# A change to a kernel

A Trainium2 kernel in raw Bass. Each change is traced through the code before it is run; then its result is given, and at the end why.

## The inputs

From the reference program:

~~~python
D_MODEL = 1024
BATCH = 1
SEQ = 512
DEPTH = 2
F_WIDTH = D_MODEL
F_GROUP_DIM = 128
F_GROUPS = F_WIDTH // F_GROUP_DIM
RET_HEADS = 4
RET_DK = D_MODEL // RET_HEADS
RET_DV = D_MODEL // RET_HEADS
RET_QK = RET_HEADS * RET_DK
RET_V = RET_HEADS * RET_DV
CHUNK = 128
ROPE_BASE = 10000.0
DECAY_OFFSET_FWD = 0.0
DECAY_OFFSET_BWD = 0.5
D_FF = 2816
CONV_WIDTH = 3
N_MOD = 6
EPS = 1e-6
IN_SIZES = (F_WIDTH, RET_QK, RET_QK, RET_V, RET_V, D_MODEL, D_MODEL)
D_IN = F_WIDTH + 2 * RET_QK + 2 * RET_V + 2 * D_MODEL
DEPTH_2 = 1
CTX_LEN = 256
GRID_W = 64
N_MOD_2 = 9
M_HEADS = 4
M_HD = 128
M_W = M_HEADS * M_HD
CONV_W = 3
POOL_WINDOWS = (2, 4, 8, 16)
POOL_GROUPS = len(POOL_WINDOWS)
POOL_W = 512
POOL_GW = POOL_W // POOL_GROUPS
MIX_W = M_W + POOL_W
M_COLS = 3 * M_W + 4 * M_HEADS
IN_COLS = M_COLS + POOL_W
_drawn_inputs = setup_inputs
def setup_inputs(seed=0):
    out = dict(first_inputs(seed))
    for name, value in second_inputs(seed + 1).items():
        if name != "x":
            out[name + "_2"] = value
    return out
def setup_inputs(seed=0):
    import zlib
    import numpy as np
    out = dict(_drawn_inputs(seed))
    spreads = {}
    factors = {'norm1_g': 6.387,
     'norm2_g': 5.009,
     'conv_b': 5.343,
     'conv_b_2': 3.691,
     'i_bias_2': 8.0,
     'head_norm_2': 4.978}
    for name, (base, spread) in spreads.items():
        noise = np.random.default_rng([zlib.crc32(name.encode()), seed]).standard_normal(out[name].shape)
        drawn = base * np.exp(spread * noise) if base else spread * noise
        out[name] = __import__('jax').numpy.asarray(drawn.astype(out[name].dtype))
    for name, factor in factors.items():
        out[name] = (out[name] * factor).astype(out[name].dtype)
    return out
~~~

## The kernel

This version passes the check below. Parts that the changes do not touch are left out, as marked.

~~~python
from contextlib import ExitStack
import numpy as np
import concourse.bass as bass
from concourse import mybir
F32 = mybir.dt.float32
F32R = mybir.dt.float32r
ALU = mybir.AluOpType
ACT = mybir.ActivationFunctionType
S = 512
C = 256
D = 1024
DT = 8
FF = 2816
NH = 4
EPS = 1e-6
GATE_ROWS = 36
NS = 4
NW = 3
AHEAD = 2
NSLOT = 18
# ... lines 21 to 28 left out
MODS = [("ada", 0, v, t) for t in range(8) for v in (1, 0)] + \
# ... lines 30 to 37 left out
        self.upto = {}
class Signal:
    def __init__(self, name, sem, plan, step=1):
        self.name, self.sem, self.step, self.n = name, sem, step, 0
# ... lines 42 to 44 left out
    def up(self, *names):
        self.n += self.step
        for name in names:
            self.value[name] = self.n
        return self.step
    def at(self, name):
        return 1 if self.dry else self.value[name]
class Lane:
# ... lines 53 to 55 left out
    def wait_ge(self, signal, *name):
        value = signal.at(name)
        if self.passed.get(signal.name, 0) < value:
            self.passed[signal.name] = value
            self.e.wait_ge(signal.sem, value)
class Ring:
    def __init__(self, name, size, plan):
        self.size, self.n = size, 0
        self.freed = [None] * size
        self.place = {} if plan.dry else plan.places[name]
        plan.places[name] = self.place
    def wait(self, lane, i):
        if self.freed[i] is not None:
            signal, was = self.freed[i]
            lane.wait_ge(signal, *was)
    def hand(self, i, signal, *freed):
        self.freed[i] = (signal, freed)
    def take(self, lane, name, signal, *freed):
        i = self.n % self.size
        self.n += 1
        self.wait(lane, i)
# ... lines 77 to 82 stand in the diff
    def before(self, *name):
        return self.place[name][1] if name in self.place else None
class Walk:
    def __init__(self, load=None, work=None):
        self.load, self.work = load, work
        self.n, self.d, self.done = 16, 0, {("ada", 0, 0), ("ada", 0, 1)}
        self.whole = True
        self.behind = []
        self.pace, self.ticks = (1, 1), 0
    @staticmethod
    def vectors(m):
        which, l, v, t = MODS[m]
        return 2 if which == "mod" and v < 6 else 1
    def half_step(self):
# ... lines 97 to 104 left out
        if d == 1:
            self.n += 1
            which, l, v, t = MODS[m]
            if t == 7:
                self.done.add((which, l, v))
    def step(self):
        for _ in range(2 if self.d == 0 else 1):
            self.half_step()
# ... lines 113 to 115 left out
    def tick(self):
        if self.whole and self.n < len(MODS) and self.vectors(self.n) == 1:
            self.step()
        else:
            self.half_step()
        self.ticks += 1
        some, of = self.pace
        if self.ticks * some // of > (self.ticks - 1) * some // of:
            self.advance()
    def advance(self):
        if self.behind and next(self.behind[0], "over") == "over":
            self.behind.pop(0)
    def drain(self):
        while self.behind:
            self.advance()
def program(nc, ws, wm, xT, cT, params, cond, consts, sel_d, out, plan):
    dry, chunks, upto = plan.dry, plan.chunks, plan.upto
    signals = {}
    ctx = ExitStack()
    with ctx:
        def signal(name, step=1):
# ... lines 137 to 140 left out
        mm = signal("mm")
        whi, hi, ev, sq = (signal(n) for n in ("whi", "hi", "ev", "sq"))
        wlo, lo, dv, ssq, modv = (signal(n) for n in ("wlo", "lo", "dv", "ssq", "modv"))
# ... lines 144 to 147 left out
        par_in, cond_in, idn_in, dft_in, c_in, rope_in, sel_in, mask_in, stored = (
# ... lines 149 to 152 left out
        HH = sb("HH", [128, DT, S], F32R)
        HL = sb("HL", [128, DT, S], F32R)
        GH = sb("GH", [128, NSLOT, S], F32R)
        GL = sb("GL", [128, NSLOT, S], F32R)
# ... lines 157 to 163 left out
        MOD = sb("MOD", [128, 2, 48])
# ... lines 165 to 169 left out
        IDN = sb("IDN", [128, 128])
# ... lines 171 to 174 left out
        TAB = sb("TAB", [128, 2048])
        MASK = TAB[:, 0:896]
        ROPE = [TAB[:, 896:1408], TAB[:, 1408:1920]]
        SEL = TAB[0:GATE_ROWS, 0:1024]
# ... lines 179 to 186 left out
        GC = sb("GC", [128, 10, GATE_ROWS])
# ... lines 188 to 191 left out
        GT = sb("GT", [GATE_ROWS, 4, 768])
        T0, T1, T2, T3 = (GT[:, i, :] for i in range(4))
        DR = GT[0:2, 2, 0:S]
        UH, UL = GHf[:, 0:3072], GLf[:, 0:3072]
        PS = [ctx.enter_context(nc.psum_tensor(f"ps{i}", [128, S], F32)) for i in range(8)]
        STAT, DEN = PS[6], PS[7]
        banks = Ring("banks", 6, plan)
        sa = Ring("sa", 4, plan)
        sd = Ring("sd", 3, plan)
        sw = Ring("sw", 5, plan)
        sn = Ring("sn", 2, plan)
        def SA(*name):
            return SCR[:, sa.of(*name), :]
# ... lines 205 to 210 left out
        def bank(*name):
            return PS[banks.of(*name)]
        def par(name, i, n=1):
            return PAR[:, PCOLS[name] + i:PCOLS[name] + i + n]
        def slot(i, n=S):
            return GH[:, i, 0:n], GL[:, i, 0:n]
        def hx(k, n=S):
            return HH[:, k, 0:n], HL[:, k, 0:n]
        def hc(k):
            a = (k % 2) * 256
            return GH[:, 14 + k // 2, a:a + 256], GL[:, 14 + k // 2, a:a + 256]
# ... lines 222 to 277 left out
        def tensor(e):
            pe = Lane(e)
            cur = {"n": -1, "used": 8}
            def block(*specs):
                if cur["used"] + len(specs) > 8:
                    cur["n"] += 1
                    cur["used"] = 0
                    if dry:
                        chunks.append([])
                    pe.wait_ge(wlo, "w", cur["n"])
                if dry:
                    chunks[cur["n"]].extend(specs)
                a = cur["used"] * 128
                cur["used"] += len(specs)
                b = cur["used"] * 128
                return WH[:, cur["n"] % NW, a:b], WL[:, cur["n"] % NW, a:b]
            def close():
                cur["used"] = 8
            def mm3(o, wh, wl, mh, ml, start, stop):
                e.matmul(o, wh, mh, start=start, stop=False)
                e.matmul(o, wh, ml, start=False, stop=False)
                return e.matmul(o, wl, mh, start=False, stop=stop)
            def ended(inst, *names):
                inst.then_inc(mm.sem, mm.up(*names, ("w", cur["n"])))
                for name in names:
                    upto[name] = cur["n"]
            def done(inst, *names):
                inst.then_inc(mm.sem, mm.up(*names))
                for name in names:
                    upto[name] = cur["n"]
            def take_bank(name, freed_by, *freed):
                return PS[banks.take(pe, name, freed_by, *freed)]
            def lin(name, nk, spec, mov, o, ready=None, bg=True):
                for k in range(nk):
                    if ready:
                        pe.wait_ge(lo, *ready(k))
                    wh, wl = block(spec(k))
                    inst = mm3(o, wh, wl, *mov(k), k == 0, k == nk - 1)
                    if k == nk - 1:
                        ended(inst, name)
                    elif cur["used"] == 8:
                        ended(inst)
                if bg:
                    walk.tick()
# ... lines 322 to 364 left out
            def stat_free():
                if stat["free"]:
                    s, name = stat["free"]
                    pe.wait_ge(s, *name)
# ... lines 369 to 536 left out
                def up(c):
                    p = take_bank(("up", l, c), dv, "up", l, c)
                    lin(("up", l, c), 8, lambda k: ("ffn_up", l, k * 128, c * 128), hx, p[:, :])
# ... lines 540 to 597 left out
            def swiglu(who, f, half, n, mov, ready):
                for jj in range(11):
# ... lines 600 to 605 left out
                             [p0[:, 0:n], p1[:, 0:n]], ready)
                    else:
# ... lines 608 to 615 stand in the diff
                        lambda k: slot(k, n), p[:, 0:n], lambda k: ("shid", who, half, k))
            token_mix(0)
# ... lines 618 to 624 left out
            walk.drain()
# ... lines 626 to 630 left out
            walk.behind.append(x_norms())
            swiglu("c", 0, 1, C, hc, None)
# ... lines 633 to 648 stand in the diff
                for k in range(8):
                    wh, wl = block(("w_in2", 0, k * 128, h * 128))
                    mm3(px[:, :], wh, wl, *hx(k), k == 0, k == 7)
                    inst = mm3(pc[:, 0:C], wh, wl, *hc(k), k == 0, k == 7)
                    if k == 7:
                        ended(inst, ("ux", h), ("uc", h))
# ... lines 655 to 682 stand in the diff
                for c in range(4):
                    inst = mm3(pu[c][:, :], HH[:, k, c * 128:c * 128 + 128], HL[:, k, c * 128:c * 128 + 128], wh, wl, k == 0, k == 7)
                if k == 7:
# ... lines 686 to 729 stand in the diff
                if n < 2:
                    banks.wait(pe, 4 + n % 2)
                elif SCORE_OF[n - 2][0] == "qk":
                    pe.wait_ge(lo, *SCORE_OF[n - 2])
                else:
                    pe.wait_ge(dv, *SCORE_OF[n - 2], 1)
                return PS[4 + n % 2]
            def q_and_k(h, which, P):
                a0 = h * 768
                if which < 2:
                    qk_w["wk"] = block(("w_q" if which == 0 else "w_k", h, 0, 0))
                n, cols = (S, slice(a0 + 256, a0 + 768)) if which < 2 else (C, slice(a0, a0 + 256))
                ended(mm3(P[:, 0:n], *qk_w["wk"], UH[:, cols], UL[:, cols], True, True), ("qk", h, which))
            def scores(h, c):
                P = score_bank("sc", h, c)
                if c == 0:
                    pe.wait_ge(lo, "qk", h, 2)
                done(mm3(P[:, :], *keys(h, c), *slot(12), True, True), ("sc", h, c))
            def sums(h, c):
                if c == 0:
                    if h < 2:
                        for d in range(2):
                            banks.wait(pe, 2 * h + d)
# ... lines 753 to 783 left out
            def normalize(h, d):
                pe.wait_ge(dv, "dinv", h)
                stat_free()
                for t in range(4):
# ... lines 788 to 798 stand in the diff
                    scores(h, c + 1)
                    if c < 2 and h:
                        normalize(h - 1, c)
                    elif 2 <= c < 4 and more:
# ... lines 803 to 821 left out
            def early_tile(nn):
# ... lines 823 to 827 left out
                for k in (0, 1, 2, 4, 5, 6, 7):
                    pe.wait_ge(lo, *(("po", k - 4) if k > 3 else ("mix", k)))
                    wh, wl = block(("w_out2", 0, k * 128, nn * 128))
# ... lines 831 to 841 left out
            for nn in range(4):
                pe.wait_ge(lo, "mix", 3)
                wh, wl = block(("w_out2", 0, 3 * 128, nn * 128))
# ... lines 845 to 862 left out
        def scalar(e):
            act = Lane(e)
            at = {"w": 0}
            def weights(name=None, ahead=AHEAD):
                want = -1 if name is None else upto.get(name, -1)
                while at["w"] <= min(want + ahead, len(chunks) - 1):
                    i = at["w"]
                    src, wh, _ = low_stage(i)
                    act.wait_ge(landed[i % NS], "w", i)
                    if i >= NW:
                        act.wait_ge(mm, "w", i - NW)
                    e.activation(wh, src, ACT.Copy).then_inc(whi.sem, whi.up(("w", i)))
                    at["w"] += 1
# ... lines 876 to 887 left out
            def high(dst, src, *name, **more):
                e.activation(dst, src, ACT.Identity if "bias" in more else ACT.Copy, **more).then_inc(hi.sem, hi.up(name))
# ... lines 890 to 1055 left out
            def conv_ffn(l):
# ... lines 1057 to 1064 left out
                for half in range(2):
                    for jj in range(11):
# ... lines 1067 to 1070 left out
                        for c in (j0, 22 + j0):
# ... lines 1072 to 1076 left out
                            e.activation(T, bank("up", l, c)[:, :], ACT.Identity, scale=par("cw", (l * 3 + 1) * 44 + c),
                                         bias=par("cb", l * 44 + c)).then_inc(ev.sem, ev.up(("up", l, c)))
# ... lines 1079 to 1133 left out
            def swiglu(who, f, half, n, zt):
                for jj in range(11):
# ... lines 1136 to 1140 left out
                    e.activation(T, bank("sa", who, half, jj)[:, 0:n], ACT.Silu).then_inc(ev.sem, ev.up(("sa", who, half, jj)))
                    if not pair:
                        weights(("sb", who, half, jj))
                        walk.tick()
# ... lines 1145 to 1152 stand in the diff
                    act.wait_ge(mm, "sd", who, half, nn)
                    if half == 0:
                        if who == "c" and nn == 0:
                            act.wait_ge(modv, "m", len(MODS) - 1)
                        e.activation(zt(nn), bank("sd", who, 0, nn)[:, 0:n], ACT.Copy).then_inc(ev.sem, ev.up(("sd", who, 0, nn)))
                    else:
                        act.wait_ge(dv, "sd", who, 1, nn)
# ... lines 1160 to 1176 left out
            walk.drain()
            swiglu("x", 0, 0, S, zx)
            swiglu("x", 0, 1, S, zx)
            def x_norms():
                yield from ada_out(0, 0, S, xx, (1, 0))
                act.wait_ge(mm, "sb", "x", 1, 10)
                yield from ada_norm(1, 0, S, hx)
            walk.behind.append(x_norms())
            swiglu("c", 0, 1, C, zc)
            def context_norms():
# ... lines 1187 to 1202 stand in the diff
                    T = take((name, h), lo, "u", h, part)[:, 0:n]
                    act.wait_ge(mm, "uc", h)
                    e.activation(T, bank(name, h)[:, 0:n], ACT.Identity, scale=par("cw2", 4 + h),
# ... lines 1206 to 1249 stand in the diff
                e.activation(maximum(h, d), STAT[:, :], ACT.Copy).then_inc(ev.sem, ev.up(("mx", h, d)))
            def q_and_k(h, which, P):
                weights(("qk", h, which))
                act.wait_ge(mm, "qk", h, which)
# ... lines 1254 to 1263 left out
            def score_bank(*name):
                return PS[4 + SCORES[name] % 2]
            def exponents(h, c):
                for d in range(2):
# ... lines 1268 to 1270 left out
                    src = maximum(h, d)[:, a:b]
# ... lines 1272 to 1294 left out
            def denominators(h):
# ... lines 1296 to 1298 left out
                e.activation(DR, DEN[0:2, :], ACT.Abs).then_inc(ev.sem, ev.up(("den", h)))
            for i in range(2):
                sn.hand(i, lo, "u", NH - 1, 1)
            def normalize(h, d):
                act.wait_ge(mm, "nb", h, d)
                T = SCR[:, 5 + sn.take(act, ("dn", h, d), *((lo, "mix", h) if d == 0 else (dv, "hh", h))), :]
                e.activation(T, STAT[:, :], ACT.Copy).then_inc(ev.sem, ev.up(("nb", h, d)))
                if d:
                    act.wait_ge(dv, "hh", h)
                    act.wait_ge(mm, "ss", ("hn", h - 1) if h else ("an", 1, 1))
                    e.activation(SSQ[:, :], SN("dn", h, 0), ACT.Square).then_inc(sq.sem, sq.up(("hn", h)))
# ... lines 1310 to 1320 stand in the diff
                    exponents(h, c + 1)
                    weigh(h, c)
# ... lines 1323 to 1361 left out
        def vector(e):
            dve = Lane(e)
            at = {"w": 0}
            def weights(name=None, ahead=AHEAD):
                want = -1 if name is None else upto.get(name, -1)
                while at["w"] <= min(want + ahead, len(chunks) - 1):
                    i = at["w"]
                    src, wh, wl = low_stage(i)
                    dve.wait_ge(whi, "w", i)
                    e.tensor_tensor(wl, src, wh.bitcast(F32), ALU.subtract).then_inc(wlo.sem, wlo.up(("w", i)))
                    at["w"] += 1
            def mod_work(m, d):
                which, l, v, t = MODS[m]
# ... lines 1375 to 1377 left out
                if which == "ada":
                    dve.wait_ge(ev, "silu")
                    bias, res = par("adab", l * 48 + v * 8 + t), MOD[:, l, v * 8 + t:v * 8 + t + 1]
                else:
                    dve.wait_ge(ev, "cond", d)
                    bias, res = par("bmod", v * 16 + 2 * t + d), MOD2[:, v * 8 + t, d:d + 1]
# ... lines 1384 to 1398 left out
            def made(inst, *name):
                inst.then_inc(dv.sem, dv.up(name))
            def take(name, freed_by, *freed):
                return SCR[:, 4 + sd.take(dve, name, freed_by, *freed), :]
            def low(dst, src, high_part, *name):
                dve.wait_ge(hi, *name)
                e.tensor_tensor(dst, src, high_part.bitcast(F32), ALU.subtract).then_inc(lo.sem, lo.up(name))
            def low_of(dst, src, high_part, scalar, op, *name):
                dve.wait_ge(hi, *name)
                e.scalar_tensor_tensor(out=dst, in0=src, scalar=scalar, in1=high_part.bitcast(F32), op0=op,
                                       op1=ALU.subtract).then_inc(lo.sem, lo.up(name))
# ... lines 1410 to 1443 left out
            def token_mix(l):
# ... lines 1445 to 1539 left out
                def part_a(h):
                    for w in range(2):
# ... lines 1542 to 1546 left out
                        for half in range(2):
                            A = take(("ropeA", l, h, w, half), lo, "qk", l, h, w, half)
# ... lines 1549 to 1630 left out
            def conv_ffn(l):
# ... lines 1632 to 1643 left out
                for half in range(2):
                    for jj in range(11):
# ... lines 1646 to 1660 left out
                        A, B = SA("up", l, j0), SA("up", l, 22 + j0)
# ... lines 1662 to 1734 left out
            def swiglu(who, f, half, n, zt):
                for jj in range(11):
# ... lines 1737 to 1739 left out
                    if not pair:
                        weights(("sb", who, half, jj))
                        walk.tick()
                    T = SA("sa", who, half, jj)[:, 0:n]
                    dve.wait_ge(mm, "sb", who, half, jj)
# ... lines 1745 to 1752 stand in the diff
                    if half:
                        z = zt(nn)
                        dve.wait_ge(mm, "sd", who, 1, nn)
                        dve.wait_ge(ev, "sd", who, 0, nn)
                        made(e.tensor_tensor(z, bank("sd", who, 1, nn)[:, 0:n], z, ALU.add), "sd", who, 1, nn)
# ... lines 1758 to 1767 left out
            dve.wait_ge(par_in, "par")
# ... lines 1769 to 1776 left out
            walk.drain()
            swiglu("x", 0, 0, S, zx)
            swiglu("x", 0, 1, S, zx)
            def x_norms():
                yield from ada_out(0, 0, 0.5, S, zx, xx, (1, 0))
                yield from ada_norm(1, 0, S, xx, hx)
            walk.behind.append(x_norms())
            swiglu("c", 0, 1, C, zc)
# ... lines 1785 to 1813 stand in the diff
            for T, base in ((T0, 0), (T1, 64)):
                for p, c0, n in ((px, 256, S), (pc, 0, C)):
                    e.tensor_copy(T[0:32, c0:c0 + n], p[base:base + 32, 0:n])
                    inst = e.tensor_copy(T[32:36, c0:c0 + n],
                                         p[base + 32:base + 36, n - 1::-1] if n == S else p[base + 32:base + 36, C - 1::-1])
# ... lines 1819 to 1862 stand in the diff
                return SCR[:, sw.take(dve, name, freed_by, *freed), :]
            def q_and_k(h, which, P):
                weights(("qk", h, which))
                if which < 2:
                    n, dst = S, slot(12 + which)
                else:
                    n, dst = C, (UH[:, h * 768:h * 768 + 256], UL[:, h * 768:h * 768 + 256])
                if which:
                    low_of(dst[1], P[:, 0:n], dst[0], 128.0 ** -0.5, ALU.mult, "qk", h, which)
                else:
                    low(dst[1], P[:, 0:n], dst[0], "qk", h, which)
            def score_bank(*name):
                return PS[4 + SCORES[name] % 2]
            def exponents(h, c):
                for d in range(2):
# ... lines 1878 to 1880 left out
                    if c >= 2:
                        dd = slice(0, 128) if d == 0 else slice(n - 128, n)
                        dve.wait_ge(ev, "mx", h, d)
                        dve.wait_ge(dv, "gct")
                        dve.wait_ge(sel_in, "sel")
# ... lines 1886 to 1895 left out
            def denominators(h):
                dve.wait_ge(ev, "fc")
# ... lines 1898 to 1904 left out
            def normalize(h, d):
# ... lines 1906 to 1909 left out
                if d:
                    A = SN("dn", h, 0)
                    dve.wait_ge(dv, "nrm", h, 1)
                    made(e.tensor_tensor(A, A, T, ALU.add), "hh", h)
            def head_norm(h):
                A = SN("dn", h, 0)
                dve.wait_ge(mm, "bc", ("hn", h))
                dve.wait_ge(sq, "hn", h)
                made(e.scalar_tensor_tensor(out=A, in0=A, scalar=par("hn", h), in1=STAT[:, :], op0=ALU.mult, op1=ALU.mult), "hn1", h)
                dve.wait_ge(dv, "hn1", h)
# ... lines 1920 to 1928 stand in the diff
                    exponents(h, c + 1)
# ... lines 1930 to 1966 left out
        def gpsimd(e):
# ... lines 1968 to 1988 left out
            def low(dst, src, high_part, *name):
                pool.wait_ge(hi, *name)
                e.tensor_tensor(dst, src, high_part.bitcast(F32), ALU.subtract).then_inc(plo.sem, plo.up(name))
# ... lines 1992 to 2025 left out
        def sync(e):
# ... lines 2027 to 2033 left out
            def load(i):
                if i >= NS:
                    sp.wait_ge(wlo, "w", i - NS)
                e.dma_start(stage[:, i % NS, :], ws[i]).then_inc(landed[i % NS].sem, landed[i % NS].up(("w", i)))
            e.dma_start(PAR[:, :], params).then_inc(par_in.sem, par_in.up(("par",)))
# ... lines 2039 to 2043 left out
            e.dma_start(IDN[:, :], consts[:, 0:128]).then_inc(idn_in.sem, idn_in.up(("idn",)))
# ... lines 2045 to 2048 left out
                mod_load(2 * i + 5)
            e.dma_start(DFTF, consts[:, 128:384]).then_inc(dft_in.sem, dft_in.up(("dft",)))
# ... lines 2051 to 2057 stand in the diff
                    for t in range(DT):
                        e.dma_start(xc(t), cT[t]).then_inc(c_in.sem, c_in.up(("c",)))
                if i == select_at:
                    sp.wait_ge(lo, "h", ("an", 1, 1), 7)
                    e.dma_start(SEL, sel_d).then_inc(sel_in.sem, sel_in.up(("sel",)))
                    e.dma_start(TAB[:, 1024:1280], consts[:, 4992:5248]).then_inc(sel_in.sem, sel_in.up(("sel",)))
                load(i)
            for t in range(DT):
                s = out_added(("ao", 2, 0), t)
                sp.wait_ge(*s)
# ... lines 2068 to 2073 stand in the diff
                 *[("hn", h) for h in range(NH)], ("ao", 1, 0), ("an", 2, 0), ("ao", 2, 0)]
        FIRST_SQUARE = {k: before for before, k in zip(NORMS, NORMS[1:])}
        SLOTS_FREE = {("c", 0): ("dn", 1, 1, 7), ("x", 0): ("sd", "c", 0, 7), ("x", 1): ("sd", "x", 0, 7),
                      ("c", 1): ("sd", "x", 1, 7), ("y", 0): ("sum", 3, 5, 1), ("y", 1): ("sd", "y", 0, 7)}
# ... lines 2078 to 2084 left out
        block = ctx.enter_context(nc.Block())
# ... lines 2086 to 2090 left out
def constants():
# ... lines 2092 to 2108 left out
    sel = np.zeros((GATE_ROWS, 8, 128), np.float32)
    for d2 in range(2):
# ... lines 2111 to 2113 left out
    ph = 2 * np.pi * ((j[:256, None] * j[None, :]) % 512) / 512
# ... lines 2115 to 2118 left out
    poolm = np.zeros((4, 512, 512))
# ... lines 2120 to 2127 left out
        poolm[g] = (np.kron(mean(8), mean(64)) - np.eye(512)).T
    return c, sel.reshape(GATE_ROWS, 1024), dft.astype(np.float32), poolm.astype(np.float32)
def kernel(x, c, norm1_g, norm2_g, ada_w, ada_b, w_in, w_fourier, w_ret, w_out, ffn_up, conv_w, conv_b,
# ... lines 2131 to 2135 left out
    A = lambda a: np.ascontiguousarray(a)
    consts, sel, dft, poolm = constants()
    gate = np.zeros((1024, 128), np.float32)
# ... lines 2139 to 2141 left out
    P = np.zeros((128, NP), np.float32)
    def put(name, a, at=0):
        a = A(a)
        P[:, PCOLS[name] + at:PCOLS[name] + at + a.shape[1]] = a
# ... lines 2146 to 2162 left out
    src = {"w_in": A(w_in), "w_fourier": A(w_fourier), "w_ret": A(w_ret), "w_out": A(w_out), "ffn_up": A(ffn_up),
           "ffn_down": A(ffn_down), "ada_w": A(ada_w), "w_mod": A(w_mod_2), "ffn_w_in": A(ffn_w_in_2)[0],
           "ffn_w_out": A(ffn_w_out_2)[0], "w_in2": A(w_in_2), "w_out2": A(w_out_2), "w_q": A(w_q_2)[0],
           "w_k": A(w_k_2)[0], "pool_w": A(pool_w_2)[0], "gate": gate[None], "dft": dft[None], "poolm": poolm}
# ... lines 2167 to 2186 left out
    for i, (which, l, v, t) in enumerate(MODS):
# ... lines 2188 to 2197 left out
~~~

## The check

Each version is built for the chip and then run in the instruction-level simulator with its race detector on. The run must end, and the outputs must be finite and agree with the reference within bounds. A version can fail by a data race, a semaphore race, a deadlock, NaN or inf, wrong values, a read of memory that it has not written, or a refusal by the build. The simulator fills memory that was never written with NaN and refuses most reads of bytes that still belong to an earlier tile.

## Change 1, to the kernel above

~~~diff
--- before.py
+++ after.py
@@ -77,6 +77,11 @@
         before = self.freed[i]
         self.freed[i] = (signal, freed)
         self.place[name] = i, before and (before[0].name, before[1])
+        return i
+    def put(self, lane, i, name, signal, *freed):
+        self.wait(lane, i)
+        self.freed[i] = (signal, freed)
+        self.place[name] = i, None
         return i
     def of(self, *name):
         return self.place[name][0] if name in self.place else 0
@@ -608,8 +613,6 @@
                         lin(("sa", who, half, jj), 8, lambda k: ("ffn_w_in", f, k * 128, j0 * 128), mov, p0[:, 0:n])
                         p1 = take_bank(("sb", who, half, jj), dv, "sb", who, half, jj)
                         lin(("sb", who, half, jj), 8, lambda k: ("ffn_w_in", f, k * 128, (22 + j0) * 128), mov, p1[:, 0:n])
-                if half:
-                    walk.drain()
                 for nn in range(8):
                     p = take_bank(("sd", who, half, nn), dv if half else ev, "sd", who, half, nn)
                     lin(("sd", who, half, nn), 11, lambda k: ("ffn_w_out", f, (half * 11 + k) * 128, nn * 128),
@@ -633,16 +636,37 @@
             def context_norms():
                 yield from ada_out(0, 1, C)
                 yield from ada_norm(1, 1, C)
+            walk.drain()
             walk.behind.append(context_norms())
-            walk.pace = (1, 1)
             pe.wait_ge(lo, "h", ("an", 1, 0), 7)
             for h in range(NH):
                 p = take_bank(("og", h), ev, "og", h)
-                lin(("og", h), 8, lambda k: ("w_in2", 0, k * 128, 1024 + h * 128), hx, p[:, :])
-                for _ in range(5):
-                    walk.tick()
+                lin(("og", h), 8, lambda k: ("w_in2", 0, k * 128, 1024 + h * 128), hx, p[:, :], bg=False)
+                for _ in range(BESIDE_OG[h]):
+                    walk.advance()
+            close()
+            v = {c: take_bank(("v2", c), lo, "v2", c) for c in range(2, 6)}
+            for k in range(8):
+                wh, wl = block(*[("w_in2", 0, k * 128, 512 + q * 128) for q in range(4)])
+                upto["v2x", k] = cur["n"]
+                for c in range(2, 6):
+                    at = slice((c - 2) * 128, (c - 1) * 128)
+                    inst = mm3(v[c][:, :], HH[:, k, at], HL[:, k, at], wh, wl, k == 0, k == 7)
+                if k == 7:
+                    ended(inst, ("v2x",))
+                elif cur["used"] == 8:
+                    ended(inst)
+                for _ in range(BESIDE_V2[k]):
+                    walk.advance()
             walk.drain()
             pe.wait_ge(lo, "h", ("an", 1, 1), 7)
+            px = take_bank(("gx",), dv, "gc")
+            pc = take_bank(("gc",), dv, "gc")
+            for k in range(8):
+                wh, wl = block(("gate", 0, k * 128, 0))
+                mm3(px[:, :], wh, wl, *hx(k), k == 0, k == 7)
+                inst = mm3(pc[:, 0:C], wh, wl, *hc(k), k == 0, k == 7)
+            ended(inst, ("gates",))
             for h in range(NH):
                 px = take_bank(("ux", h), dv, "ux", h)
                 pc = take_bank(("uc", h), dv, "uc", h)
@@ -655,28 +679,30 @@
                     elif cur["used"] == 8:
                         ended(inst)
             close()
-            v = [take_bank(("v2", c), lo, "v2", c) for c in range(6)]
+            v = [take_bank(("v2", c), lo, "v2", c) for c in range(2)]
             for k in range(8):
                 wh, wl = block(*[("w_in2", 0, k * 128, 512 + q * 128) for q in range(4)])
-                for c in range(6):
-                    if c < 2:
-                        a, b = (t[:, c * 128:c * 128 + 128] for t in hc(k))
-                    else:
-                        a, b = HH[:, k, (c - 2) * 128:(c - 1) * 128], HL[:, k, (c - 2) * 128:(c - 1) * 128]
-                    inst = mm3(v[c][:, :], a, b, wh, wl, k == 0, k == 7)
+                for c in range(2):
+                    inst = mm3(v[c][:, :], *(t[:, c * 128:c * 128 + 128] for t in hc(k)), wh, wl, k == 0, k == 7)
                 if k == 7:
-                    ended(inst, ("v2",))
+                    ended(inst, ("v2c",))
                 elif cur["used"] == 8:
                     ended(inst)
-            walk.step()
-            px = take_bank(("gx",), dv, "gc")
-            pc = take_bank(("gc",), dv, "gc")
-            for k in range(8):
-                wh, wl = block(("gate", 0, k * 128, 0))
-                mm3(px[:, :], wh, wl, *hx(k), k == 0, k == 7)
-                inst = mm3(pc[:, 0:C], wh, wl, *hc(k), k == 0, k == 7)
-            ended(inst, ("gates",))
             close()
+            def columns_of_gates():
+                stat_free()
+                pe.wait_ge(dv, "scans")
+                pe.wait_ge(idn_in, "idn")
+                for c in range(10):
+                    src = T3[:, c * 128:c * 128 + 128] if c < 6 else T1[:, (c - 4) * 128:(c - 3) * 128]
+                    inst = e.transpose(STAT[:, c * 36:c * 36 + 36], src, IDN[0:36, 0:36])
+                done(inst, ("tr",))
+                stat["free"] = (ev, ("fc",))
+            def running_max(h, d):
+                stat_free()
+                a = (d * 4 + h) * 128
+                done(e.matmul(STAT[:, :], SEL[:, a:a + 128], T0[:, 256:768], start=True, stop=True), ("mx", h, d))
+                stat["free"] = (ev, ("mx", h, d))
             pu = [take_bank(("pu", c), lo, "pu", c) for c in range(4)]
             for k in range(8):
                 wh, wl = block(*[("w_in2", 0, k * 128, 1552 + q * 128) for q in range(4)])
@@ -686,44 +712,12 @@
                     ended(inst, ("pu",))
                 elif cur["used"] == 8:
                     ended(inst)
+                if k == 1:
+                    columns_of_gates()
+                elif k in (4, 6):
+                    pe.wait_ge(sel_in, "sel")
+                    running_max(0, k // 2 - 2)
             close()
-            stat_free()
-            pe.wait_ge(dv, "scans")
-            pe.wait_ge(idn_in, "idn")
-            for c in range(10):
-                src = T3[:, c * 128:c * 128 + 128] if c < 6 else T1[:, (c - 4) * 128:(c - 3) * 128]
-                inst = e.transpose(STAT[:, c * 36:c * 36 + 36], src, IDN[0:36, 0:36])
-            done(inst, ("tr",))
-            stat["free"] = (ev, ("fc",))
-            def pool_out(g):
-                p = take_bank(("po", g), lo, "po", g)
-                pe.wait_ge(lo, "pm", g)
-                wh, wl = block(("pool_w", g, 0, 0))
-                ended(mm3(p[:, :], wh, wl, *slot(12 + g % 2), True, True), ("po", g))
-            pe.wait_ge(lo, "pu", 3)
-            for g in range(4):
-                p = take_bank(("pm", g), lo, "pm", g)
-                for t in range(4):
-                    ph, pl = block(*[("poolm", g, t * 128, q * 128) for q in range(4)])
-                    inst = mm3(p[:, :], GH[:, 14 + t, g * 128:g * 128 + 128], GL[:, 14 + t, g * 128:g * 128 + 128], ph, pl,
-                               t == 0, t == 3)
-                    if t == 3:
-                        ended(inst, ("pm", g))
-                    else:
-                        ended(inst)
-                if g:
-                    pool_out(g - 1)
-                walk.step()
-            pool_out(3)
-            close()
-            pe.wait_ge(lo, "u", 3, 1)
-            pe.wait_ge(lo, "v2", 5)
-            pe.wait_ge(sel_in, "sel")
-            def running_max(h, d):
-                stat_free()
-                a = (d * 4 + h) * 128
-                done(e.matmul(STAT[:, :], SEL[:, a:a + 128], T0[:, 256:768], start=True, stop=True), ("mx", h, d))
-                stat["free"] = (ev, ("mx", h, d))
             qk_w = {}
             def score_bank(*name):
                 n = SCORES[name]
@@ -788,11 +782,37 @@
                     inst = spread(DV[:, 4 * d + t:4 * d + t + 1], t)
                 done(inst, ("nb", h, d))
                 stat["free"] = (ev, ("nb", h, d))
-            for d in range(2):
-                running_max(0, d)
-            for which in range(3):
-                q_and_k(0, which, score_bank("qk", 0, which))
+            def pool_mean(g):
+                if g == 0:
+                    pe.wait_ge(lo, "pu", 3)
+                p = PS[banks.put(pe, g % 2, ("pm", g), lo, "pm", g)]
+                for t in range(4):
+                    ph, pl = block(*[("poolm", g, t * 128, q * 128) for q in range(4)])
+                    inst = mm3(p[:, :], GH[:, 14 + t, g * 128:g * 128 + 128], GL[:, 14 + t, g * 128:g * 128 + 128], ph, pl,
+                               t == 0, t == 3)
+                    if t == 3:
+                        ended(inst, ("pm", g))
+                    else:
+                        ended(inst)
+            def pool_out(g):
+                p = PS[banks.put(pe, 2 + g % 2, ("po", g), lo, "po", g)]
+                pe.wait_ge(lo, "pm", g)
+                wh, wl = block(("pool_w", g, 0, 0))
+                ended(mm3(p[:, :], wh, wl, *hx(g % 2), True, True), ("po", g))
+            pe.wait_ge(lo, "u", 3, 1)
+            pe.wait_ge(lo, "v2", 1)
+            pool_mean(0)
+            q_and_k(0, 0, score_bank("qk", 0, 0))
+            pool_out(0)
+            q_and_k(0, 1, score_bank("qk", 0, 1))
+            pool_mean(1)
+            q_and_k(0, 2, score_bank("qk", 0, 2))
+            pool_out(1)
+            pool_mean(2)
+            pool_mean(3)
+            pool_out(2)
             scores(0, 0)
+            pool_out(3)
             for h in range(NH):
                 more = h + 1 < NH
                 for c in range(5):
@@ -1145,8 +1165,6 @@
                     act.wait_ge(dv, "sb", who, half, jj)
                     act.wait_ge(mm, *SLOTS_FREE[who, half])
                     high(GH[:, jj, 0:n], T, "shid", who, half, jj)
-                if half:
-                    walk.drain()
                 for nn in range(8):
                     weights(("sd", who, half, nn))
                     walk.tick()
@@ -1187,16 +1205,29 @@
                 yield from ada_out(0, 1, C, xc, (1, 1))
                 act.wait_ge(mm, "sb", "c", 1, 10)
                 yield from ada_norm(1, 1, C, hc)
+            walk.drain()
             walk.behind.append(context_norms())
-            walk.pace = (1, 1)
             for h in range(NH):
                 weights(("og", h))
-                walk.tick()
-                for _ in range(5):
-                    walk.tick()
+                for _ in range(BESIDE_OG[h]):
+                    walk.advance()
                 act.wait_ge(mm, "og", h)
                 e.activation(Z[:, h, :], bank("og", h)[:, :], ACT.Sigmoid).then_inc(ev.sem, ev.up(("og", h)))
+            for k in range(8):
+                weights(("v2x", k))
+                for _ in range(BESIDE_V2[k]):
+                    walk.advance()
             walk.drain()
+            act.wait_ge(mm, "v2x")
+            for c in range(2, 6):
+                high(GH[:, 6 + c, :], bank("v2", c)[:, :], "v2", c)
+            weights(("gates",))
+            act.wait_ge(dv, "d1")
+            e.activation(T2, T1, ACT.Abs).then_inc(ev.sem, ev.up(("a1",)))
+            act.wait_ge(ev, "a1")
+            e.activation(T2, T2, ACT.Exp, scale=-1.0).then_inc(ev.sem, ev.up(("a2",)))
+            act.wait_ge(ev, "a2")
+            e.activation(T2, T2, ACT.Ln, bias=1.0).then_inc(ev.sem, ev.up(("a3",)))
             for h in range(NH):
                 weights(("uc", h))
                 for part, (name, n, a) in enumerate((("ux", S, h * 768 + 256), ("uc", C, h * 768))):
@@ -1206,44 +1237,17 @@
                                  bias=par("cb2", h)).then_inc(ev.sem, ev.up((name, h)))
                     act.wait_ge(dv, name, h)
                     e.activation(T, T, ACT.Silu).then_inc(ev.sem, ev.up(("silu", h, part)))
-                    act.wait_ge(mm, "sd", "c", 1, 7)
                     act.wait_ge(ev, "silu", h, part)
                     high(UH[:, a:a + n], T, "u", h, part)
-            weights(("v2",))
-            act.wait_ge(mm, "v2")
-            for c in range(6):
+            weights(("v2c",))
+            act.wait_ge(mm, "v2c")
+            for c in range(2):
                 high(GH[:, 6 + c, :], bank("v2", c)[:, :], "v2", c)
-            walk.step()
-            weights(("gates",))
-            act.wait_ge(dv, "d1")
-            e.activation(T2, T1, ACT.Abs).then_inc(ev.sem, ev.up(("a1",)))
-            act.wait_ge(ev, "a1")
-            e.activation(T2, T2, ACT.Exp, scale=-1.0).then_inc(ev.sem, ev.up(("a2",)))
-            act.wait_ge(ev, "a2")
-            e.activation(T2, T2, ACT.Ln, bias=1.0).then_inc(ev.sem, ev.up(("a3",)))
             weights(("pu",))
-            act.wait_ge(mm, "pu")
-            act.wait_ge(mm, "gates")
-            for c in range(4):
-                high(GH[:, 14 + c, :], bank("pu", c)[:, :], "pu", c)
             act.wait_ge(dv, "gct")
             act.wait_ge(mm, "tr")
             e.activation(GC[:, 6:10, :].rearrange("p a b -> p (a b)"), STAT[:, 216:360], ACT.Exp,
                          scale=-1.0).then_inc(ev.sem, ev.up(("fc",)))
-            def pool_high(g):
-                weights(("po", g))
-                act.wait_ge(mm, "po", g)
-                high(HH[:, 4 + g, :], bank("po", g)[:, :], "po", g, scale=par("ps", g))
-            for g in range(4):
-                weights(("pm", g))
-                act.wait_ge(mm, "pm", g)
-                if g >= 2:
-                    act.wait_ge(mm, "po", g - 2)
-                high(GH[:, 12 + g % 2, :], bank("pm", g)[:, :], "pm", g)
-                if g:
-                    pool_high(g - 1)
-                walk.step()
-            pool_high(3)
             def running_max(h, d):
                 act.wait_ge(mm, "mx", h, d)
                 act.wait_ge(padd, "out+", ("ao", 0, 0), 6)
@@ -1310,11 +1314,33 @@
             def head_norm(h):
                 act.wait_ge(dv, "hn2", h)
                 high(HH[:, h, :], SN("dn", h, 0), "mix", h)
+            def pool_mean(g):
+                weights(("pm", g))
+                act.wait_ge(mm, "pm", g)
+                if g >= 2:
+                    act.wait_ge(mm, "po", g - 2)
+                high(HH[:, g % 2, :], bank("pm", g)[:, :], "pm", g)
+            def pool_out(g):
+                weights(("po", g))
+                act.wait_ge(mm, "po", g)
+                high(HH[:, 4 + g, :], bank("po", g)[:, :], "po", g, scale=par("ps", g))
             for d in range(2):
                 running_max(0, d)
-            for which in range(3):
-                q_and_k(0, which, score_bank("qk", 0, which))
+            act.wait_ge(mm, "pu")
+            for c in range(4):
+                high(GH[:, 14 + c, :], bank("pu", c)[:, :], "pu", c)
+            pool_mean(0)
+            q_and_k(0, 0, score_bank("qk", 0, 0))
+            pool_out(0)
+            q_and_k(0, 1, score_bank("qk", 0, 1))
+            pool_mean(1)
+            q_and_k(0, 2, score_bank("qk", 0, 2))
+            pool_out(1)
+            pool_mean(2)
+            pool_mean(3)
+            pool_out(2)
             exponents(0, 0)
+            pool_out(3)
             for h in range(NH):
                 more = h + 1 < NH
                 for c in range(5):
@@ -1745,8 +1771,6 @@
                     dve.wait_ge(ev, "sa", who, half, jj)
                     made(e.tensor_tensor(T, bank("sb", who, half, jj)[:, 0:n], T, ALU.mult), "sb", who, half, jj)
                     low(GL[:, jj, 0:n], T, GH[:, jj, 0:n], "shid", who, half, jj)
-                if half:
-                    walk.drain()
                 for nn in range(8):
                     weights(("sd", who, half, nn))
                     walk.tick()
@@ -1785,29 +1809,19 @@
             def context_norms():
                 yield from ada_out(0, 1, 0.5, C, zc, xc, (1, 1))
                 yield from ada_norm(1, 1, C, xc, hc)
+            walk.drain()
             walk.behind.append(context_norms())
-            walk.pace = (1, 1)
             for h in range(NH):
                 weights(("og", h))
-                walk.tick()
-                for _ in range(5):
-                    walk.tick()
+                for _ in range(BESIDE_OG[h]):
+                    walk.advance()
+            for k in range(8):
+                weights(("v2x", k))
+                for _ in range(BESIDE_V2[k]):
+                    walk.advance()
             walk.drain()
-            for h in range(NH):
-                weights(("uc", h))
-                for part, (name, n, a) in enumerate((("ux", S, h * 768 + 256), ("uc", C, h * 768))):
-                    T, p = SA(name, h), bank(name, h)
-                    dve.wait_ge(ev, name, h)
-                    made(e.scalar_tensor_tensor(out=T[:, 1:n], in0=p[:, 0:n - 1], scalar=par("cw2", h), in1=T[:, 1:n],
-                                                op0=ALU.mult, op1=ALU.add), "tap", name, h)
-                    dve.wait_ge(dv, "tap", name, h)
-                    made(e.scalar_tensor_tensor(out=T[:, 0:n - 1], in0=p[:, 1:n], scalar=par("cw2", 8 + h), in1=T[:, 0:n - 1],
-                                                op0=ALU.mult, op1=ALU.add), name, h)
-                    low(UL[:, a:a + n], T[:, 0:n], UH[:, a:a + n], "u", h, part)
-            weights(("v2",))
-            for c in range(6):
+            for c in range(2, 6):
                 low(GL[:, 6 + c, :], bank("v2", c)[:, :], GH[:, 6 + c, :], "v2", c)
-            walk.step()
             weights(("gates",))
             dve.wait_ge(mm, "gates")
             px, pc = bank("gx"), bank("gc")
@@ -1819,44 +1833,59 @@
                     made(inst, "gc")
             ib, fb = par("ib", 0)[0:36, :], par("fb", 0)[0:36, :]
             dve.wait_ge(dv, "gc")
+            made(e.tensor_scalar(T1, T1, fb, None, ALU.add), "d1")
             made(e.tensor_scalar(T0, T0, ib, None, ALU.add), "d0")
-            made(e.tensor_scalar(T1, T1, fb, None, ALU.add), "d1")
             made(e.memset(T3, 1.0), "d01")
+            def gates_sum():
+                dve.wait_ge(ev, "a3")
+                made(e.scalar_tensor_tensor(out=T1, in0=T1, scalar=0.0, in1=T2, op0=ALU.min, op1=ALU.subtract), "d2")
+                dve.wait_ge(dv, "d2")
+                made(e.tensor_tensor_scan(T2, T3, T1, 0.0, ALU.mult, ALU.add), "d3")
+            def gates_maximum():
+                dve.wait_ge(dv, "d3")
+                made(e.tensor_tensor(T0, T0, T2, ALU.subtract), "d4")
+                dve.wait_ge(dv, "d4")
+                made(e.tensor_tensor_scan(T1, T3, T0, 0.0, ALU.mult, ALU.max), "d5")
+            def gates_order():
+                dve.wait_ge(dv, "d5")
+                made(e.tensor_tensor(T2, T2, T1, ALU.add), "d6")
+                dve.wait_ge(dv, "d6")
+                e.tensor_copy(T3[0:32, :], T0[0:32, :])
+                e.tensor_copy(T3[32:36, 0:256], T0[32:36, 255::-1])
+                made(e.tensor_copy(T3[32:36, 256:768], T0[32:36, 767:255:-1]), "d7")
+            def gates_last():
+                dve.wait_ge(dv, "d7")
+                e.tensor_copy(T0[0:32, 256:768], T1[0:32, 256:768])
+                made(e.tensor_copy(T0[32:36, 256:768], T1[32:36, 767:255:-1]), "d8")
+                dve.wait_ge(dv, "d8")
+                e.tensor_copy(T1[0:32, 256:768], T2[0:32, 256:768])
+                made(e.tensor_copy(T1[32:36, 256:768], T2[32:36, 767:255:-1]), "scans")
+            for h in range(NH):
+                weights(("uc", h))
+                if h == 1:
+                    gates_sum()
+                elif h == 2:
+                    gates_maximum()
+                elif h == 3:
+                    gates_order()
+                for part, (name, n, a) in enumerate((("ux", S, h * 768 + 256), ("uc", C, h * 768))):
+                    T, p = SA(name, h), bank(name, h)
+                    dve.wait_ge(ev, name, h)
+                    made(e.scalar_tensor_tensor(out=T[:, 1:n], in0=p[:, 0:n - 1], scalar=par("cw2", h), in1=T[:, 1:n],
+                                                op0=ALU.mult, op1=ALU.add), "tap", name, h)
+                    dve.wait_ge(dv, "tap", name, h)
+                    made(e.scalar_tensor_tensor(out=T[:, 0:n - 1], in0=p[:, 1:n], scalar=par("cw2", 8 + h), in1=T[:, 0:n - 1],
+                                                op0=ALU.mult, op1=ALU.add), name, h)
+                    low(UL[:, a:a + n], T[:, 0:n], UH[:, a:a + n], "u", h, part)
+            gates_last()
+            weights(("v2c",))
+            for c in range(2):
+                low(GL[:, 6 + c, :], bank("v2", c)[:, :], GH[:, 6 + c, :], "v2", c)
             weights(("pu",))
-            dve.wait_ge(ev, "a3")
-            made(e.scalar_tensor_tensor(out=T1, in0=T1, scalar=0.0, in1=T2, op0=ALU.min, op1=ALU.subtract), "d2")
-            dve.wait_ge(dv, "d2")
-            made(e.tensor_tensor_scan(T2, T3, T1, 0.0, ALU.mult, ALU.add), "d3")
-            dve.wait_ge(dv, "d3")
-            made(e.tensor_tensor(T0, T0, T2, ALU.subtract), "d4")
-            dve.wait_ge(dv, "d4")
-            made(e.tensor_tensor_scan(T1, T3, T0, 0.0, ALU.mult, ALU.max), "d5")
-            dve.wait_ge(dv, "d5")
-            made(e.tensor_tensor(T2, T2, T1, ALU.add), "d6")
-            dve.wait_ge(dv, "d6")
-            e.tensor_copy(T3[0:32, :], T0[0:32, :])
-            e.tensor_copy(T3[32:36, 0:256], T0[32:36, 255::-1])
-            made(e.tensor_copy(T3[32:36, 256:768], T0[32:36, 767:255:-1]), "d7")
-            dve.wait_ge(dv, "d7")
-            e.tensor_copy(T0[0:32, 256:768], T1[0:32, 256:768])
-            made(e.tensor_copy(T0[32:36, 256:768], T1[32:36, 767:255:-1]), "d8")
-            dve.wait_ge(dv, "d8")
-            e.tensor_copy(T1[0:32, 256:768], T2[0:32, 256:768])
-            made(e.tensor_copy(T1[32:36, 256:768], T2[32:36, 767:255:-1]), "scans")
+            dve.wait_ge(mm, "tr")
+            made(e.tensor_copy(GC[:, 0:6, :].rearrange("p a b -> p (a b)"), STAT[:, 0:216]), "gct")
             for c in range(4):
                 low(GL[:, 14 + c, :], bank("pu", c)[:, :], GH[:, 14 + c, :], "pu", c)
-            dve.wait_ge(mm, "tr")
-            made(e.tensor_copy(GC[:, 0:6, :].rearrange("p a b -> p (a b)"), STAT[:, 0:216]), "gct")
-            def pool_low(g):
-                weights(("po", g))
-                low_of(HL[:, 4 + g, :], bank("po", g)[:, :], HH[:, 4 + g, :], par("ps", g), ALU.mult, "po", g)
-            for g in range(4):
-                weights(("pm", g))
-                low(GL[:, 12 + g % 2, :], bank("pm", g)[:, :], GH[:, 12 + g % 2, :], "pm", g)
-                if g:
-                    pool_low(g - 1)
-                walk.step()
-            pool_low(3)
             for i in range(5):
                 sw.hand(i, lo, "u", NH - 1, 1)
             def take_wide(name, freed_by, *freed):
@@ -1920,9 +1949,24 @@
                 dve.wait_ge(ev, "og", h)
                 made(e.tensor_tensor(A, A, Z[:, h, :], ALU.mult), "hn2", h)
                 low(HL[:, h, :], A, HH[:, h, :], "mix", h)
-            for which in range(3):
-                q_and_k(0, which, score_bank("qk", 0, which))
+            def pool_mean(g):
+                weights(("pm", g))
+                low(HL[:, g % 2, :], bank("pm", g)[:, :], HH[:, g % 2, :], "pm", g)
+            def pool_out(g):
+                weights(("po", g))
+                low_of(HL[:, 4 + g, :], bank("po", g)[:, :], HH[:, 4 + g, :], par("ps", g), ALU.mult, "po", g)
+            pool_mean(0)
+            q_and_k(0, 0, score_bank("qk", 0, 0))
+            pool_out(0)
+            q_and_k(0, 1, score_bank("qk", 0, 1))
+            pool_mean(1)
+            q_and_k(0, 2, score_bank("qk", 0, 2))
+            pool_out(1)
+            pool_mean(2)
+            pool_mean(3)
+            pool_out(2)
             exponents(0, 0)
+            pool_out(3)
             for h in range(NH):
                 more = h + 1 < NH
                 for c in range(5):
@@ -2051,7 +2095,7 @@
             e.dma_start(TAB[:, 896:1920], consts[:, 384:1408]).then_inc(rope_in.sem, rope_in.up(("rope",)))
             e.dma_start(MASK, consts[:, 1408:2304]).then_inc(mask_in.sem, mask_in.up(("mask", 0, 0)))
             context_at = upto.get(("o", 1, 7), 0) + NS + 1
-            select_at = upto.get(("og", 3), 0) + NS + 1
+            select_at = upto.get(("gates",), 0) + NS + 1
             for i in range(6, nch):
                 if i == context_at:
                     sp.wait_ge(mm, "o", 1, 7)
@@ -2068,6 +2112,8 @@
                 e.dma_start(out[t], X[:, t, :]).then_inc(stored.sem, stored.up(("out",)))
             sp.wait_ge(stored, "out")
         EARLY = [6, 2]
+        BESIDE_OG = [1, 1, 4, 4]
+        BESIDE_V2 = [1, 0, 1, 2, 2, 2, 1, 1]
         NORMS = [("n1", 0), *[("r", 0, h) for h in range(NH)], ("n2", 0),
                  ("n1", 1), *[("r", 1, h) for h in range(NH)], ("n2", 1),
                  ("an", 0, 1), ("fin",), ("an", 0, 0), ("ao", 0, 0), ("an", 1, 0), ("ao", 0, 1), ("an", 1, 1),
~~~

### Trace

1. Hunks in order.
- `Ring.put` is added: it fixes a bank index, waits on `freed[i]`, and leaves `n` unchanged.
- PE: the drain inside `swiglu` goes. `og` uses `BESIDE_OG` advances. `v2` is split: chunks 2..5 run beside the norms (`v2x`), and chunks 0..1 come later (`v2c`). The gates move ahead of `ux`/`uc`. `columns_of_gates` and `running_max(0, d)` move inside the `pu` loop (STAT, GT, SEL). `poolm`/`pool_w` interleave with `q_and_k` on banks 0..3.
- ACT: the same reordering. The pool means land in `HH[:, 0:2]` instead of GH slots 12/13, and `running_max(0, d)` precedes the `pu` evacuation.
- DVE: the gate scans are split into four parts among the `uc` heads. `gct` comes ahead of the `pu` lows.
- SP: `select_at` follows `("gates",)`. Two tables, `BESIDE_OG` and `BESIDE_V2`, are added.

2. `put` against `take`. Both wait on the old owner and record the new one. `pool_mean(g)` uses bank g%2 and `pool_out(g)` bank 2+g%2. Bank 0 passes from `pm 0` to `pm 2` behind `lo ("pm", 0)`, and `sums` for h < 2 waits banks 2h and 2h+1. Later uses of `banks` are partly left out and are not judged.

3. Removed drains. `x_norms` may now be advanced by the ticks of the `sd` loops, and the new `walk.drain()` after `swiglu("c", 0, 1, ...)` stands on all three engines. PE advances after its product, ACT and DVE after `weights`. The order of the norms stays that of `NORMS`.

4. `og` and `v2x` banks. Four banks for `og`, then four for `v2`: entries b+4 and b+5 are fresh in the six, while b+6 and b+7 wait on `ev og 0` and `og 1`. `gx` and `gc` wait on `og 2` and `og 3`. Each is signalled by ACT without needing a later PE instruction.

5. GH slots. Does `high(GH[:, 6 + c, :], ...)` for c = 2..5 overwrite slots 8..10 while `sd c 1` reads them? ACT does `act.wait_ge(mm, "v2x")` first, and PE issues `v2x` after the last `sd`. The PSUM page says matmuls start and complete in program order, so slots 0..10 are free. The same wait replaces the removed `act.wait_ge(mm, "sd", "c", 1, 7)` for UH.

6. HH reuse. `pool_mean` writes `HH[:, 0:2]` after `act.wait_ge(mm, "pu")`, and `pu` is the last reader of the normalized input. For g = 2 ACT waits `mm ("po", 0)`. `mix 0` overwrites row 0 only after ACT has waited `po 2`. Closed.

7. Gate scans. `d1` precedes `d0`; ACT's abs waits `d1`. `d2` waits `a3`, `d3` waits `d2` (hence `d01`), `d4` waits `d3` (hence `d0`), `d5` waits `d4`, and `d7` and `d8` follow. No edge is lost.

8. SEL. With the gates chunk as G, `select_at` is G+5. The blocked load is later than the gates chunk, and the awaited `lo ("h", ("an", 1, 1), 7)` precedes the gates on every engine. That wait cannot need chunk G+5.

9. Chunk numbers. The gates fill chunk G with 8 blocks. `ux`/`uc` fill G+1..G+4. `v2c` fills G+5..G+8 at two k per chunk. `pu` fills G+9..G+12: k = 0,1 in G+9; 2,3 in G+10; 4,5 in G+11; 6,7 in G+12. Call the `pu` chunks P0..P3. The signals `("w", P0)`, `("w", P1)` and `("w", P2)` come from `elif cur["used"] == 8: ended(inst)` at k = 1, 3 and 5, and `("w", P3)` at k = 7. At k = 4 `used` is 4, so nothing is signalled.

10. PE in the `pu` loop. At k = 1, after `("w", P0)`, `columns_of_gates` waits `dv "scans"`, transposes into STAT, signals `tr`, and sets `stat["free"] = (ev, ("fc",))`. `scans` is issued by DVE in `gates_last()`, before `weights(("pu",))`, so that wait is met. At k = 4, `running_max(0, 0)` calls `stat_free()`, which does `pe.wait_ge(s, *name)` on `ev ("fc",)`. PE passes to k = 5 only once `fc` has come.

11. When does ACT issue `fc`? Its order is `weights(("v2c",))`, two `high`, `weights(("pu",))`, `act.wait_ge(dv, "gct")`, `act.wait_ge(mm, "tr")`, then the Exp that signals `fc`. In `weights`, `want = upto[("pu",)]`. That is P3, since `ended(inst, ("pu",))` runs at k = 7. The loop runs while `at["w"] <= min(want + ahead, len(chunks) - 1)` with AHEAD = 2, so up to P5. The cap does not bite: the eight chunks' worth of `poolm` blocks and more follow.

12. The trips of that call. `weights(("v2c",))` ended at G+10 = P1. Then:
- i = P2 waits `mm ("w", P2 - 3)`, the last `v2c` chunk: met.
- i = P3 waits `("w", P0)`: k = 1, met.
- i = P4 waits `("w", P1)`: k = 3, met.
- i = P5 waits `("w", P2)`: signalled at k = 5 only.

ACT stops at i = P5, ahead of the Exp. PE stops at k = 4 on `fc`.

13. Can anything break the ring? Could `("w", P2)` be met by another `mm` increment? `mm` is counted by one lane in program order, and PE, blocked before k = 5, issues none. `done` in `running_max` names no `"w"` and stands behind the wait anyway. Could STAT's `free` be another name? `columns_of_gates` set it last. Could `at["w"]` already be past P5? Reaching it earlier would need the same wait.

14. DVE joins the cycle: its own `weights(("pu",))` waits `whi ("w", P5)`, which ACT has not issued, so `gct` is not issued either, and `fc` needs `gct` too. The earlier order placed the transposes after the whole `pu` loop, so k = 7 never depended on `fc`. Per-k entries were made for `v2x` (`upto["v2x", k]`), but `pu` has only its final entry.

15. Remaining places, briefly. The `qk` and pool interleave has the same order on all three engines, and `score_bank` for `qk 0 2` waits `lo qk 0 0`, issued earlier. These places lie beyond the stop. The earlier phases (steps 3 to 8) show no failure.

16. Weighing: the cycle PE (k = 4 on `fc`) → ACT (P5 on `("w", P2)`) → PE (k = 5) holds on every schedule, because both lanes are in program order and no value is timing dependent. No earlier race or stale read was found. The forecast is a deadlock in the `pu` loop.

Verdict before the run: it deadlocks (chance of passing: 3 in 100).

### Result

The version deadlocked.

~~~text
DeadlockException: Deadlock detected!
simulate(): machine quiescent with 74 timeline(s) still parked — deadlock:
  core 0 I-13485: parked on SemWait { wait: SyncWait { sync_type: semaphore, id: 103, ant_name: Some("s_ev"), wait_mode: sem_ge_imm, wait_value: Some(315), wait_reg: None }, receive_overhead_ns: 29 }
  core 0 I-13502:
~~~

## Trying a fix

Steps 10 to 14 found it: `s_ev` at 315 is likely PE's `fc` wait; the message is cut. ACT and DVE need a lookahead ending at P4. Separately, `qk 0 2` reads `w_k` in P6 after `pool_mean(1)` entered P8, so P9 may overwrite it; it moves earlier.

~~~diff
--- before.py
+++ after.py
@@ -806,6 +806,6 @@
             pool_out(0)
             q_and_k(0, 1, score_bank("qk", 0, 1))
+            q_and_k(0, 2, score_bank("qk", 0, 2))
             pool_mean(1)
-            q_and_k(0, 2, score_bank("qk", 0, 2))
             pool_out(1)
             pool_mean(2)
@@ -1244,5 +1244,5 @@
             for c in range(2):
                 high(GH[:, 6 + c, :], bank("v2", c)[:, :], "v2", c)
-            weights(("pu",))
+            weights(("pu",), 1)
             act.wait_ge(dv, "gct")
             act.wait_ge(mm, "tr")
@@ -1334,6 +1334,6 @@
             pool_out(0)
             q_and_k(0, 1, score_bank("qk", 0, 1))
+            q_and_k(0, 2, score_bank("qk", 0, 2))
             pool_mean(1)
-            q_and_k(0, 2, score_bank("qk", 0, 2))
             pool_out(1)
             pool_mean(2)
@@ -1882,5 +1882,5 @@
             for c in range(2):
                 low(GL[:, 6 + c, :], bank("v2", c)[:, :], GH[:, 6 + c, :], "v2", c)
-            weights(("pu",))
+            weights(("pu",), 1)
             dve.wait_ge(mm, "tr")
             made(e.tensor_copy(GC[:, 0:6, :].rearrange("p a b -> p (a b)"), STAT[:, 0:216]), "gct")
@@ -1960,6 +1960,6 @@
             pool_out(0)
             q_and_k(0, 1, score_bank("qk", 0, 1))
+            q_and_k(0, 2, score_bank("qk", 0, 2))
             pool_mean(1)
-            q_and_k(0, 2, score_bank("qk", 0, 2))
             pool_out(1)
             pool_mean(2)
~~~

With `ahead` 1 the last trip is P4, whose wait on `("w", P1)` is met at k = 3, before PE needs `fc`; P3 is cast for k = 6. With `qk 0 2` before `pool_mean(1)`, its read of P6 precedes the last `("w", P6)` signal, so P9 waits for it. The order is equal on the three engines and the block layout is unchanged. Left-out lines, such as the scratch rings and later banks, may hide another fault. Chance of passing: 77 in 100.

The patched version passed the check.

The run confirms that the `pu` loop ends and that the whole patched version passes (not run on a chip). "need a lookahead ending at P4" is too strict: `ahead` 0, ending at P3, also serves. P5 is cast later, and `gct` still waits for P4. By the code, `weights(("tr",))` ahead of `fc` would serve too, since `done` records P0, but with a later `weights` call, such as `weights(("pu",))`, between `fc` and `running_max(0, 1)`, because k = 6 needs P3. No run tested the `qk 0 2` move alone, so its hazard rests on the code.

## Why change 1 failed

The rule comes from the code: each lane issues in order, so a `weights` call ahead of an answer that PE awaits may need only signals that PE gives before that wait. Before the change, the transposes and `running_max` stood after the whole `pu` loop, with all its chunk signals already given. A chip would hang too, since the hang page of the Trainium skill lists an unsatisfiable set of semaphore waits as a cause.

The trace in hindsight. The forecast was right, and step 12 decided it. Step 4's "fresh in the six" is false: the banks wait on earlier `sd` owners, likely `sd c 1 6` and `sd c 1 7`; no effect here. Step 15 passes over the `qk 0 2` hazard, which lies in printed lines: it compares the order on the three engines, but not which chunk `qk_w["wk"]` sits in when `ended` signals. The failing run stopped before that place, and the patched version moves the call. Step 2 set left-out bank uses aside.

To carry over. When PE work that waits on another engine moves inside a weight loop, check that every `weights` call ahead of that engine's answer needs no chunk signal that PE issues only behind its wait, counting `ahead` and `NW`. When a block is kept for a later product, check that the last signal that names its own chunk comes with or after that product; earlier signals of that chunk do no harm, since `up` keeps the last value.
